# A change to a kernel

A Trainium2 kernel in raw Bass. Each change is traced through the code before it is run; then its result is given, and at the end why.

## The inputs

From the reference program:

~~~python
D_MODEL = 1024
BATCH = 1
SEQ = 128
DEPTH = 2
DEC_BATCH = 1
DEC_SEQ = 1024
PAST_LEN = 128
GRID_W = 64
EPS = 1e-6
N_BRANCH = 3
FN_WIDTH = D_MODEL // 4
FN_GROUPS = 4
POOL_WINDOWS = (2, 4, 8, 16)
POOL_WIDTH = D_MODEL // 4
POOL_GC = POOL_WIDTH // len(POOL_WINDOWS)
N_HEADS = 8
QK_NOPE = D_MODEL // 16
QK_ROPE = D_MODEL // 32
V_DIM = D_MODEL // 16
Q_RANK = D_MODEL // 4
KV_RANK = D_MODEL // 8
ATT_WIDTH = N_HEADS * V_DIM
ROPE_THETA = 10000.0
Q_BLOCK = 128
IN_SIZES = (FN_WIDTH, FN_WIDTH, POOL_WIDTH, POOL_WIDTH, Q_RANK, KV_RANK, QK_ROPE, ATT_WIDTH, N_BRANCH * D_MODEL)
IN_WIDTH = sum(IN_SIZES)
kernel_name = "hybrid_fourier_pool_mla_diffusion_step"
_drawn_inputs = setup_inputs
def setup_inputs(seed: int = 0) -> dict:
    key = jax.random.key(seed)
    ks = jax.random.split(key, 24)
    f32 = jnp.float32
    def nrm(k, shape, s):
        return jax.random.normal(k, shape, f32) * s
    return {
        'x_prompt': nrm(ks[0], (BATCH, SEQ, D_MODEL), 1.0),
        'x_sample': nrm(ks[1], (DEC_BATCH, DEC_SEQ, D_MODEL), 1.0),
        'cache_ckv': nrm(ks[2], (DEC_BATCH, DEPTH, PAST_LEN, KV_RANK), 1.0),
        'cache_krope': nrm(ks[3], (DEC_BATCH, DEPTH, PAST_LEN, QK_ROPE), 1.0),
        'c': nrm(ks[4], (DEC_BATCH, D_MODEL), 1.0),
        'c_ctx': nrm(ks[5], (D_MODEL,), 1.0),
        'norm_g': 1.0 + nrm(ks[6], (DEPTH, D_MODEL), 0.02),
        'w_mod': nrm(ks[7], (DEPTH, D_MODEL, 3 * D_MODEL), 0.5 * D_MODEL ** -0.5),
        'b_mod': nrm(ks[8], (DEPTH, 3 * D_MODEL), 0.01),
        'w_in': nrm(ks[9], (DEPTH, D_MODEL, IN_WIDTH), D_MODEL ** -0.5),
        'pool_w': nrm(ks[10], (DEPTH, len(POOL_WINDOWS), POOL_GC, POOL_GC), POOL_GC ** -0.5),
        'pool_scale': 1.0 + nrm(ks[11], (DEPTH, POOL_WIDTH), 0.02),
        'q_norm_g': 1.0 + nrm(ks[12], (DEPTH, Q_RANK), 0.02),
        'w_q_up': nrm(ks[13], (DEPTH, Q_RANK, N_HEADS * (QK_NOPE + QK_ROPE)), Q_RANK ** -0.5),
        'kv_norm_g': 1.0 + nrm(ks[14], (DEPTH, KV_RANK), 0.02),
        'w_kv_up': nrm(ks[15], (DEPTH, KV_RANK, N_HEADS * (QK_NOPE + V_DIM)), KV_RANK ** -0.5),
        'w_br_a': nrm(ks[16], (DEPTH, FN_WIDTH, D_MODEL), FN_WIDTH ** -0.5),
        'w_br_b': nrm(ks[17], (DEPTH, POOL_WIDTH, D_MODEL), POOL_WIDTH ** -0.5),
        'w_br_c': nrm(ks[18], (DEPTH, ATT_WIDTH, D_MODEL), ATT_WIDTH ** -0.5),
        'w_out': nrm(ks[19], (DEPTH, D_MODEL, D_MODEL), D_MODEL ** -0.5),
        'final_norm_g': 1.0 + nrm(ks[20], (D_MODEL,), 0.02),
    }
def setup_inputs(seed=0):
    import zlib
    import numpy as np
    out = dict(_drawn_inputs(seed))
    spreads = {}
    factors = {'cache_ckv': 8.0,
     'cache_krope': 8.0,
     'norm_g': 2.944,
     'b_mod': 3.979,
     'pool_scale': 8.0,
     'q_norm_g': 8.0,
     'w_q_up': 2.746,
     'kv_norm_g': 2.918,
     'final_norm_g': 2.947}
    for name, (base, spread) in spreads.items():
        noise = np.random.default_rng([zlib.crc32(name.encode()), seed]).standard_normal(out[name].shape)
        drawn = base * np.exp(spread * noise) if base else spread * noise
        out[name] = __import__('jax').numpy.asarray(drawn.astype(out[name].dtype))
    for name, factor in factors.items():
        out[name] = (out[name] * factor).astype(out[name].dtype)
    return out
~~~

## The kernel

This version passes the check below. Parts that the changes do not touch are left out, as marked.

~~~python
import numpy as np
from concourse import mybir
from concourse.alu_op_type import AluOpType as ALU
F32 = mybir.dt.float32
F32R = mybir.dt.float32r
ACT = mybir.ActivationFunctionType
AX = mybir.AxisListType
P = 128
D = 1024
DEPTH = 2
SEQ = 128
LAT = 1024
PAST = 128
TOK = LAT + SEQ
TT = TOK // P
KF = D // P
CH = 384
NCH = TOK // CH
CT = CH // P
HEADS = 8
NOPE, ROPE, VDIM = 64, 32, 64
QR, KVR = 256, 128
KEYS = LAT + PAST + SEQ
KS = KEYS // P
EPS = 1e-6
GRID_W = 64
WINDOWS = (2, 4, 8, 16)
COL_AIN, COL_AZ, COL_BIN, COL_BZ, COL_Q, COL_KV, COL_CZ, COL_G = 0, 256, 512, 768, 1024, 1280, 1440, 1952
LATENT = QR + KVR + 32
TOK_UNITS = tuple((COL_AIN + P * i, P) for i in range(2)) + tuple((COL_Q + P * i, min(P, LATENT - P * i)) for i in range(4))
FEAT_COLS = tuple(COL_BIN + P * i for i in range(2)) + tuple(COL_AZ + P * i for i in range(2)) \
    + tuple(COL_BZ + P * i for i in range(2)) + tuple(COL_CZ + P * i for i in range(4))
PAD = 8
SAMPLE0, PROMPT0, POOLW = PAD, PAD + LAT + 2 * PAD, LAT + SEQ + 4 * PAD
KVW = 224
def make_tables():
    n = np.arange(P)
    def cs(r, length, scale):
        ang = 2 * np.pi * ((n[:, None] * (8 * n[None, :] + r)) % length) / length if length == LAT \
            else 2 * np.pi * ((n[:, None] * n[None, :]) % length) / length
        return np.cos(ang) * scale, np.sin(ang) * scale
# ... lines 42 to 69 left out
    sign = np.tile(np.r_[-np.ones(8), np.ones(8)], 2)
# ... lines 71 to 86 left out
def bank_plan():
    phases = []
    def add(layer, name, first, banks, count):
        phases.append(((layer, name), first, banks, count))
# ... lines 91 to 94 left out
    for l in range(DEPTH):
# ... lines 96 to 101 left out
        add(l, "chan", 0, 6, 6)
        add(l, "attn", 6, 2, len(attention_items()))
        add(l, "score", 0, 5, HEADS * (3 * TT - 2))
        add(l, "mixed", 5, 1, HEADS * GROUPS)
        add(l, "gate", 0, 3, 3 * 3 * KF)
# ... lines 107 to 122 left out
GATE_ROWS = 17
BRANCH_TILES = ((0, 2), (2, 4), (4, 8))
LATER = [(0, m) for m in range(16, 24)] + [(l, m) for l in range(1, DEPTH) for m in range(24)]
OUT_COLS = ((0, 256), (256, 640), (640, 1024))
OUT_TILES = ((4, 6), (0, 3), (3, 6))
OUT_DEST = (0, 1, 2, 3, 4, 5, 0, 1)
NORM_IN_OUT = {5: (0, 0, 3), 6: (0, 3, 6), 7: (0, 6, 8)}
NORM_IN_ROWS = {1: 1, 4: 2}
def later(u):
    units = 3 * KF - 2
    return range(len(LATER) * min(u, units) // units, len(LATER) * min(u + 1, units) // units)
def later_item(n):
    n0 = later(GATE_ROWS)[0]
    return ("later", n) if n < n0 else ("last", n - n0)
TILES = HEADS * TT
GROUPS = 5
K_CHUNKS = ((0, 512), (512, 768), (768, 1280))
K_PLACES = (0, 512, 0)
def parts(m):
    return 1 if m % TT == 8 else 3
def score_item(m, c):
    h, j = divmod(m, TT)
    return h * (3 * TT - 2) + 3 * j + c
STEPS = TILES + 3
PE_STEP = (("turn", 0), ("score", 0), ("mix", 0), ("turn", 1), ("score", 1), ("mix", 1),
           ("turn", 2), ("score", 2), ("mix", 2))
DVE_STEP = (("beside", 0), ("unmix", 0), ("low", 0), ("sum", 0), ("max", 0), ("low", 1),
            ("max", 1), ("low", 2))
GATE_STEPS = (TILES - TT + 2, TILES - TT + 4)
BESIDE_STEPS = (1, 2, 3, 4, 5, 6)
def mix_slots(s):
    slots = [None, None, None]
    h, j = divmod(s, TT)
    if j in (3, 5, 7) and h < HEADS:
        slots[1], slots[2] = (h, (j - 3) // 2, (0, 1)), (h, (j - 3) // 2, (2, 3, 4))
    if j in (4, 6, 8) and h < HEADS:
        slots = [(h, (j - 4) // 2, (5,)), (h, (j - 4) // 2, (6, 7)), (h, (j - 4) // 2, (8,))]
    if h and j == 0:
        slots[1], slots[2] = (h - 1, 3, (0, 1)), (h - 1, 3, (2, 3, 4))
    if h and j == 1:
        slots = [(h - 1, 3, (5,)), (h - 1, 3, (6, 7)), (h - 1, 3, (8,))]
    if h and j == 2:
        slots[1] = (h - 1, 4, (0,))
    return slots
VALUE_PARTS = ((0, 9), (9, 10))
def new_values(s):
    h, j = divmod(s, TT)
    return (h // 2, j - 1) if h % 2 == 0 and 0 < h < HEADS and j in (1, 2) else None
def turned(m, c):
    if not 0 <= m < TILES:
        return None
    if parts(m) == 3:
        return c
    return 0 if c == 2 else None
def mixed_in(s):
    for slot in mix_slots(s):
        if slot and (slot[2][-1] == 8 or slot[1] == 4):
            return slot[:2]
    return None
def beside(s):
    h, j = divmod(s, TT)
    if j in BESIDE_STEPS and h + 1 < HEADS:
        n = BESIDE_STEPS.index(j)
        return [("qk"[n // 3], h + 1, n % 3)]
    return []
def attention_items():
    order = [(kind, 0, i) for kind in "kq" for i in range(3)]
    for s in range(STEPS):
        if 1 <= s <= TILES:
            order += [("t", s - 1, g) for g in range(parts(s - 1))]
        order += beside(s)
    return {key: n for n, key in enumerate(order)}
def hybrid_step(nc, x_prompt, x_sample, cache_ckv, cache_krope, c, c_ctx, norm_g, w_mod, b_mod, w_in,
                pool_w, pool_scale, q_norm_g, w_q_up, kv_norm_g, w_kv_up, w_br_a, w_br_b, w_br_c,
                w_out, final_norm_g, tab, y_prompt, y_sample, new_ckv, new_krope, park_hi, park_lo, rows_mid):
    plan = bank_plan()
    base = 16512
    class Region:
        def __init__(self, start, size):
            self.at, self.end = start, start + size
        def put(self, name, shape, dt=F32):
            t = nc.alloc_sbuf_tensor_at(name, [P] + shape, dt, offset=self.at)
            self.at += (4 * int(np.prod(shape)) + 31) // 32 * 32
            assert self.at <= self.end, name
            return t
# ... lines 208 to 213 left out
    def region(name):
        return Region(*starts[name])
# ... lines 216 to 227 left out
    XB = r.put("branch_high_ab", [2, TOK], F32R)
# ... lines 229 to 256 left out
    BR = region("br").put("branch", [KF, TOK])
    BS = region("br").put("branch_split", [KF, TOK], F32R)
# ... lines 259 to 266 left out
    XH = r.put("xn_high", [KF, TOK], F32R)
    XL = r.put("xn_low", [KF, TOK], F32R)
    r = region("xy")
    qhatT = r.put("qhatT", [2, TOK], F32R)
    V = r.put("values", [KS, HEADS * VDIM])
# ... lines 272 to 278 left out
    XR = r.put("spectrum", [2, 2, 6, P])
    H = region("r2").put("rows", [TT, D])
    Y = region("r2").put("merged", [KF, TOK])
# ... lines 282 to 288 left out
    PT = r.put("probsT", [2, 2, 9, 2 * P], F32R)
# ... lines 290 to 292 left out
    U = r.put("dft_u", [8, 256])
# ... lines 294 to 322 left out
    PS = nc.alloc_psum_tensor("ps", [P, 8, 512], F32)
    sems = {}
    def S(name):
        if name not in sems:
            sems[name] = nc.alloc_semaphore(name)
        return sems[name]
# ... lines 329 to 331 left out
    SMALL = 16 * 13
    attn = attention_items()
    def item(l, phase, n):
        first, banks, start = plan[(l, phase)]
        return first + n % banks, start[n % banks] + n // banks
    def pe_takes(pe, l, phase, n):
        b, use = item(l, phase, n)
        if use:
            pe.wait_ge(bank_free[b], use)
        return b
    def filled(eng, l, phase, n):
        b, use = item(l, phase, n)
        eng.wait_ge(bank_full[b], use + 1)
        return b
    def read_out(eng, l, phase, n):
        b, use = item(l, phase, n)
        eng.wait_ge(bank_free[b], use + 1)
    units = []
    unit_at = {}
    def unit(key, srcs, split, release):
        unit_at[key] = len(units)
        units.append((srcs, split, release))
# ... lines 354 to 357 left out
    def split_unit(key, srcs, dest, release):
        nonlocal n_split
        unit(key, srcs, n_split, None)
        split_plan.append((unit_at[key], dest, last_in.get(dest)))
        last_in[dest] = release
        n_split += 1
    def wcols(w, l, c0, width=P):
        return w[l].rearrange("(k p) n -> p k n", p=P)[:, :, c0:c0 + width]
# ... lines 366 to 393 left out
    def split_dest(d):
        if d >= 6:
            return wlat[:, :, :, P * (d - 6):min(P * (d - 5), LATENT)]
        return bs[:, 4 + d if d < 2 else d - 2]
    def head_columns(h):
        u, c0 = h % 2, h * (NOPE + ROPE)
        yield wq[:, u, :, 0:NOPE + ROPE], wq_low[:, u, :, 0:NOPE + ROPE], wq_raw[:, :, c0:c0 + NOPE + ROPE]
        for a2 in range(2):
            cols = slice(NOPE + ROPE + 16 * a2, NOPE + ROPE + 16 * a2 + 16)
            src = wq_raw[:, :, c0 + NOPE + 16 * a2:c0 + NOPE + 16 * a2 + 16]
            yield (wq[:, u, :, cols].rearrange("p k (f e) -> p k f e", e=8),
                   wq_low[:, u, :, cols].rearrange("p k (f e) -> p k f e", e=8),
                   src.rearrange("p k (f e) -> p k f e", e=8)[:, :, ::-1, :])
    def raw_unit(n):
        if n in in_place:
            return ws_raw[:, in_place[n], 1]
        return raw[:, n % 4, :, 0:units[n][0][0][2].shape[-1]]
    split_no = {u: k for k, (u, _, _) in enumerate(split_plan)}
    split_k = {key: split_no[n] for key, n in unit_at.items() if n in split_no}
    def turned_place(m, gg, part):
        h, j = divmod(m, TT)
        if j == 8:
            return PTp[:, part:part + 1, :]
        return PT[:, (j // 2) % 2, part, 3 * gg:3 * gg + 3, (j % 2) * P:(j % 2) * P + P]
    def pair_values(pair, k0, k1):
        return V[:, k0:k1, pair * P:(pair + 1) * P].rearrange("p k (h v) -> p k h v", h=2)
    def sums_place(m):
        j = m % TT
        return rinvTp[:] if j == 8 else rinvT[:, (j // 2) % 2, (j % 2) * P:(j % 2) * P + P]
    def arrived(eng, n):
        eng.wait_ge(raw_in[n % 4], arrived_at[n])
    def load_units(sp, lo, hi):
        for n in range(lo, hi):
            srcs = units[n][0]
            if n >= 4:
                _, k, release = units[n - 4]
                if k is not None:
                    sp.wait_ge(S("split_low"), k + 1)
                elif len(release) == 1:
                    sp.wait_ge(S("mod_sum"), release[0])
                else:
                    filled(sp, *release)
            for k0, k1, src in srcs:
                sp.dma_start(raw_unit(n)[:, k0:k1, :], src).then_inc(raw_in[n % 4], 16)
    def load_branch(sp, l, u):
        b3, j = divmod(u, KF)
        k0, k1 = BRANCH_TILES[b3]
        sp.dma_start(wbr[:, u % 2, 0:k1 - k0, :], wcols((w_br_a, w_br_b, w_br_c)[b3], l, j * P))\
            .then_inc(S(f"branch_in{u % 2}"), 16)
    def branch_high(k):
        return XB[:, k % 2, :] if k < 4 else BS[:, k - 4, :]
    def rows_arrived(eng, ch, times):
        eng.wait_ge(S(f"rows_in{ch}"), 16 * CT * times)
    def low_done(eng, n):
        eng.wait_ge(S("xn_low_even"), (n + 1) // 2)
        if n // 2:
            eng.wait_ge(S("xn_low_odd"), n // 2)
    Y_PIECES = [(ch, j) for ch in range(NCH) for j in range(KF - 1)] + [(ch, KF - 1) for ch in range(NCH)]
    def y_low_done(eng, l, ch):
        eng.wait_ge(S("y_low"), NCH * KF * l + (18, 22, 24)[ch])
    def cond_parts(c):
        return [(0, 0, CH)] if (c + 1) * CH <= LAT else [(0, 0, LAT - c * CH), (1, LAT - c * CH, CH)]
# ... lines 456 to 458 left out
    def _(sp):
# ... lines 460 to 467 left out
        def load_rows(t):
            sp.dma_start(H[:, t, :], xs[:, t, :] if t < 8 else x_prompt[0]).then_inc(S(f"rows_in{t // CT}"), 16)
# ... lines 470 to 481 left out
        for l in range(DEPTH):
# ... lines 483 to 498 left out
            if l:
                for dst, src in ((q_scale, "q_scale"), (pool_mat, "vec_zero")):
                    sp.dma_start(dst[:], tab[src]).then_inc(S("const_in"), 16)
            sp.wait_ge(S("const_in"), 48 + 32 * l)
            for g in range(4):
                o = 64 * (g % 2)
                sp.dma_start(pool_mat[o:o + 64, g // 2, o:o + 64], pool_w[l, g]).then_inc(S("small_in"), 16)
            load_units(sp, unit_at[("feat", l, 2)], unit_at[("feat", l, 9)] + 1)
            sp.wait_ge(S("lat_ready"), l + 1)
            sp.dma_start(new_ckv[0, l], kvk[:, 9, 0:KVR]).then_inc(S("stored"), 16)
            sp.dma_start(new_krope[0, l], kvk[:, 9, KVR:KVR + ROPE]).then_inc(S("stored"), 16)
            sp.wait_ge(S("parked"), 16 * 6 * (l + 1))
            filled(sp, l, "feat", 29)
            sp.dma_start(seq_dft[:], tab["seq_dft"]).then_inc(S("dft_in"), 16)
            sp.dma_start(chan_dft[:], tab["chan_dft"]).then_inc(S("dft_in"), 16)
            filled(sp, l, "attn", attn[("k", HEADS - 1, 2)])
            load_units(sp, unit_at[("gate", l, 0)], unit_at[("gate", l, 1)] + 1)
            for u in range(2):
                load_branch(sp, l, u)
            def back(full, parked, k0, k1, name, ch=None):
                sl = slice(0, TOK) if ch is None else slice(ch * CH, (ch + 1) * CH)
                sp.dma_start(full[:, k0:k1, sl].bitcast(F32), parked[:, k0:k1, sl]).then_inc(S(name), 16)
            filled(sp, l, "score", (HEADS - 1) * (3 * TT - 2) - 1)
            sp.wait_ge(S("v_ready"), HEADS * (l + 1))
            back(XH, park_hi, 0, KF, "xn_high_back")
            back(XL, park_lo, 3, 4, "xn_back")
            filled(sp, l, "score", HEADS * (3 * TT - 2) - 1)
            back(XL, park_lo, 0, 3, "xn_back")
            back(XL, park_lo, 4, 6, "xn_back")
            filled(sp, l, "attn", attn[("t", TILES - 2, 2)])
            for ch in range(NCH):
                back(XL, park_lo, 6, KF, f"xn_back{ch}", ch)
            at_unit = unit_at[("gate", l, 1)] + 1
            filled(sp, l, "mixed", HEADS * GROUPS - 1)
            for u in range(2, 3 * KF):
# ... lines 534 to 536 left out
                load_units(sp, at_unit, unit_at[("gate", l, u)] + 1)
                at_unit = max(at_unit, unit_at[("gate", l, u)] + 1)
            filled(sp, l, "branch", 3 * (3 * KF - 3) + 2)
            load_branch(sp, l, 3 * KF - 1)
# ... lines 541 to 564 left out
    def _(act):
        a = nc.scalar
        def split_high(key):
            k = split_k[key]
            n, dest, free_after = split_plan[k]
            arrived(act, n)
            if free_after:
                filled(act, *free_after)
            a.activation(split_dest(dest)[:, 0], raw_unit(n), ACT.Copy).then_inc(S("split_high"), 1)
        def squares(l, ch, out=xhat):
            if l and out is not xhat:
                act.wait_ge(S("rows_added"), 3 * TT * l)
            if l * NCH + ch:
                act.wait_ge(S("roots"), l * NCH + ch)
            for tt in range(CT):
                t = ch * CT + tt
                if tt and out is not xhat:
                    act.wait_ge(S("squares"), (l * NCH + ch) * CT + tt)
                if l == 0:
# ... lines 584 to 588 left out
        def roots(l, ch):
            act.wait_ge(S("mean_sq"), l * NCH + ch + 1)
            a.activation(root[:], ssq[:], ACT.Sqrt).then_inc(S("roots"), 1)
# ... lines 592 to 614 left out
        for l in range(DEPTH):
# ... lines 616 to 689 left out
            def exps(m, c):
                if c == 0:
                    act.wait_ge(S("negmax"), l * TILES + m + 1)
                    if m >= 2:
                        filled(act, l, "attn", attn[("t", m - 2, parts(m - 2) - 1)])
                n = score_item(m, c)
                b = filled(act, l, "score", n)
                w = CH if parts(m) == 3 else P
                a.activation((P0, P1)[m % 2][:, c * CH:c * CH + w], PS[:, b, 0:w], ACT.Exp,
                             bias=negmax[:, m % 2:m % 2 + 1], accum_out=partsum[:, m % 2, c:c + 1])\
                    .then_inc(bank_free[b], 1)
            def turned_high(m, gg):
                h, j = divmod(m, TT)
                b = filled(act, l, "attn", attn[("t", m, gg)])
                if m == 0 and gg == 0:
                    act.wait_ge(S("stored"), 32 * (l + 1))
                if gg == 0:
                    if j < 8 and h * 4 + j // 2 >= 2:
                        hh, gr = divmod(h * 4 + j // 2 - 2, 4)
                        filled(act, l, "mixed", hh * GROUPS + gr)
                    if j == 8 and h:
                        filled(act, l, "mixed", h * GROUPS - 1)
                n = parts(m)
                ins = a.activation(turned_place(m, gg, 0), PS[:, b, 0:n * P].rearrange("p (k c) -> p k c", k=n), ACT.Copy)
                if gg == n - 1:
                    if j < 8 and j % 2 == 0 and h * 4 + j // 2 >= 2:
                        hh, gr = divmod(h * 4 + j // 2 - 2, 4)
                        act.wait_ge(S("gated"), (l * HEADS + hh) * GROUPS + gr + 1)
                    if j == 8 and h:
# ... lines 719 to 721 left out
            def lift(hh, gr):
                G = hh * GROUPS + gr
                w = 2 * P if gr < 4 else P
                b = filled(act, l, "mixed", G)
                if l * HEADS * GROUPS + G:
                    act.wait_ge(S("gated"), l * HEADS * GROUPS + G)
                rows = slice(VDIM * (hh % 2), VDIM * (hh % 2) + VDIM)
                lows = slice(VDIM * (1 - hh % 2), VDIM * (1 - hh % 2) + VDIM)
                a.activation(mixed_out[rows, 0:w], PS[lows, b, 0:w], ACT.Copy).then_inc(S("lifted"), 1)
            def beside_high(kind, h, i):
                if kind == "q":
                    sl = slice(i * CH, (i + 1) * CH)
                    read_out(act, l, "attn", attn[(kind, h, i)])
                    if h >= 2 and i == 0:
                        filled(act, l, "score", (h - 1) * (3 * TT - 2) - 1)
                    a.activation(qT[:, h % 2, 0, sl], qtmp[:, i % 2, :], ACT.Copy).then_inc(S("q_high"), 1)
                elif kind == "k":
                    b = filled(act, l, "attn", attn[(kind, h, i)])
                    c0, c1 = K_CHUNKS[i]
                    o = K_PLACES[i]
                    act.wait_ge(S("q_low"), (l * HEADS + h) * 3 + (3 if h else 0))
                    if i == 2:
                        act.wait_ge(S("k_low"), (l * HEADS + h) * 3 + 1)
                    elif l * HEADS + h:
                        act.wait_ge(S("k_low"), (l * HEADS + h) * 3)
                    a.activation(ktmp[0:NOPE, o:o + c1 - c0], PS[0:NOPE, b, 0:c1 - c0], ACT.Copy).then_inc(bank_free[b], 1)
            def values_high(pair, part):
                k0, k1 = VALUE_PARTS[part]
                if pair:
                    filled(act, l, "mixed", 2 * pair * GROUPS - 2 + part)
                else:
                    for n in (KS - 2, KS - 1):
                        read_out(act, l, "val", n)
                    filled(act, l, "seq", 11)
                a.activation(vh[:, k0:k1, 0:4:3, :], pair_values(pair, k0, k1), ACT.Copy).then_inc(S("v_high"), 1)
            for i in range(3):
# ... lines 758 to 762 left out
            for s in range(STEPS):
                if s and mixed_in(s - 1):
                    lift(*mixed_in(s - 1))
                for c in range(3):
                    if turned(s - 1, c) is not None:
                        turned_high(s - 1, turned(s - 1, c))
                    if s < TILES and c < parts(s):
                        exps(s, c)
                    if c == 0 and s:
                        for it in beside(s - 1):
                            if it[0] == "q":
                                beside_high(*it)
                for it in beside(s):
                    if it[0] == "k":
                        beside_high(*it)
                if new_values(s):
                    values_high(*new_values(s))
# ... lines 780 to 782 left out
            def branch_tile_high(k):
                a.activation(branch_high(k), BR[:, k, :], ACT.Copy).then_inc(S("br_high"), 1)
            def branch_weights_high(u):
                k0, k1 = BRANCH_TILES[u // KF]
                act.wait_ge(S(f"branch_in{u % 2}"), 16 * (l * 3 * KF // 2 + u // 2 + 1))
                a.activation(wbr_high[:, u % 2, 0:k1 - k0, :], wbr[:, u % 2, 0:k1 - k0, :], ACT.Copy)\
                    .then_inc(S("wbr_high"), 1)
            act.wait_ge(S("q_low"), HEADS * 3 * (l + 1))
            branch_tile_high(0)
            branch_tile_high(1)
            branch_weights_high(0)
            def y_high(ch, j):
                sl = slice(ch * CH, (ch + 1) * CH)
                if ch == 0 and j == 0:
                    act.wait_ge(S("y_sum"), 48 * l + 45)
                if j == KF - 1:
                    act.wait_ge(S("y_sum"), 48 * l + 45 + ch + 1)
                a.activation(XH[:, j, sl], Y[:, j, sl], ACT.Copy).then_inc(S("y_high"), 1)
# ... lines 801 to 849 left out
    def _(pool):
        g = nc.gpsimd
        def split_low(key):
            k = split_k[key]
            n, dest, _ = split_plan[k]
            pool.wait_ge(S("split_high"), k + 1)
            d = split_dest(dest)
            g.tensor_tensor(d[:, 1], raw_unit(n), d[:, 0].bitcast(F32), ALU.subtract).then_inc(S("split_low"), 1)
        def norm_low(l, ch, f0=0, f1=KF):
            for f in range(f0 + f0 % 2, f1, 2):
                n = l * NCH * KF + ch * KF + f
                pool.wait_ge(S("xn_high"), n + 1)
                sl = slice(ch * CH, (ch + 1) * CH)
                g.tensor_tensor(XL[:, f, sl], vtmp[:, (ch * KF + f) % 3, :], XH[:, f, sl].bitcast(F32),
                                ALU.subtract).then_inc(S("xn_low_even"), 1)
# ... lines 865 to 868 left out
        for l in range(DEPTH):
# ... lines 870 to 904 left out
            def own_done():
                for name, value in done.items():
                    if value:
                        pool.wait_ge(S(name), value)
            def values_low(pair, part):
                own_done()
                done["v_ready"] += 1
                pool.wait_ge(S("v_high"), l * HEADS + 2 * pair + part + 1)
                k0, k1 = VALUE_PARTS[part]
                g.tensor_tensor(vh[:, k0:k1, 1:3, :], pair_values(pair, k0, k1), vh[:, k0:k1, 0:4:3, :].bitcast(F32),
                                ALU.subtract).then_inc(S("v_ready"), 1)
            def q_low(h, i):
                own_done()
                done["q_low"] += 1
                pool.wait_ge(S("q_high"), (l * HEADS + h) * 3 + i + 1)
                sl = slice(i * CH, (i + 1) * CH)
                g.tensor_tensor(qT[:, h % 2, 1, sl], qtmp[:, i % 2, :], qT[:, h % 2, 0, sl].bitcast(F32), ALU.subtract)\
                    .then_inc(S("q_low"), 1)
            def k_split(h, i):
                own_done()
                n = (l * HEADS + h) * 3 + i
                done["k_low"] = n + 1
                read_out(pool, l, "attn", attn[("k", h, i)])
                c0, c1 = K_CHUNKS[i]
                x = ktmp[0:NOPE, K_PLACES[i]:K_PLACES[i] + c1 - c0]
                g.tensor_copy(kT[0:NOPE, h % 2, 0, c0:c1], x).then_inc(S("k_high"), 1)
                pool.wait_ge(S("k_high"), n + 1)
                g.tensor_tensor(kT[0:NOPE, h % 2, 1, c0:c1], x, kT[0:NOPE, h % 2, 0, c0:c1].bitcast(F32), ALU.subtract)\
                    .then_inc(S("k_low"), 1)
            def gated(hh, gr):
                own_done()
                done["gated"] += 1
                G = hh * GROUPS + gr
# ... lines 938 to 947 left out
            def head_weights(h):
                own_done()
                done["wq_ready"] = l * HEADS + h + 1
                filled(pool, l, "attn", attn[("q", h - 2, 2)])
                for hi, lo, src in head_columns(h):
                    ins = g.tensor_copy(hi, src)
                ins.then_inc(S("wq_high"), 1)
                pool.wait_ge(S("wq_high"), l * HEADS + h + 1)
                for hi, lo, src in head_columns(h):
                    ins = g.tensor_tensor(lo, src, hi.bitcast(F32), ALU.subtract)
                ins.then_inc(S("wq_ready"), 1)
# ... lines 959 to 992 left out
            def branch_weights_low(u):
                k0, k1 = BRANCH_TILES[u // KF]
                pool.wait_ge(S("wbr_high"), l * 3 * KF + u + 1)
                g.tensor_tensor(wbr_low[:, u % 2, 0:k1 - k0, :], wbr[:, u % 2, 0:k1 - k0, :],
                                wbr_high[:, u % 2, 0:k1 - k0, :].bitcast(F32), ALU.subtract).then_inc(S("wbr_low"), 1)
            def merged(u, ch):
                q = 3 * (u - KF) + ch
                sl = slice(ch * CH, (ch + 1) * CH)
                read_out(pool, l, "branch", 3 * u + ch)
                if u < 2 * KF:
                    read_out(pool, l, "branch", 3 * (u - KF) + ch)
                else:
                    pool.wait_ge(S("y_sum"), 48 * l + q - 23)
                g.tensor_tensor(Y[:, u % KF, sl], Y[:, u % KF, sl], prod[:, q % 2, :], ALU.add).then_inc(S("y_sum"), 1)
# ... lines 1007 to 1035 left out
    def _(dve):
        v = nc.vector
        def norm_factors(l, ch):
            gch = l * NCH + ch
            dve.wait_ge(S("squares"), CT * (gch + 1))
            v.tensor_scalar(ssq[:], ssq[:], 1.0 / D, EPS, ALU.mult, ALU.add).then_inc(S("mean_sq"), 1)
            dve.wait_ge(S("roots"), gch + 1)
            v.reciprocal(rinv[:], root[:]).then_inc(S("rinv"), 1)
            dve.wait_ge(S("rinv"), gch + 1)
        def norm_rows(ch):
            for tt in range(CT):
                v.tensor_scalar(xhat[:, tt, :], H[:, ch * CT + tt, :], rinv[:, tt:tt + 1], None, ALU.mult)\
                    .then_inc(S("xhat"), 1)
        def final_rows(ch):
            norm_factors(DEPTH, ch)
            if ch == 0:
                dve.wait_ge(S("final_in"), 16)
            for tt in range(CT):
                t = ch * CT + tt
                v.scalar_tensor_tensor(H[:, t, :], H[:, t, :], rinv[:, tt:tt + 1], finalB[:], ALU.mult,
                                       ALU.mult).then_inc(S("y_rows"), 1)
        def norm_dve(l, ch, f0=0, f1=KF):
            for f in range(f0, f1):
                n = ch * KF + f
                read_out(dve, l, "norm", n)
                if l and f == 0:
                    filled(dve, l - 1, "out", 2 * TT + ch * CT + CT - 1)
                sl = slice(ch * CH, (ch + 1) * CH)
                v.tensor_copy(XH[:, f, sl], vtmp[:, n % 3, :]).then_inc(S("xn_high"), 1)
                if f % 2:
                    dve.wait_ge(S("xn_high"), l * NCH * KF + n + 1)
                    v.tensor_tensor(XL[:, f, sl], vtmp[:, n % 3, :], XH[:, f, sl].bitcast(F32), ALU.subtract)\
                        .then_inc(S("xn_low_odd"), 1)
        def later_modulation(n):
            l, m = LATER[n]
            b = filled(dve, 0, *later_item(n))
            if n:
                dve.wait_ge(S("mod_ready"), n)
            v.tensor_reduce(mod_pair[:], PS[:, b, 0:2 * P].rearrange("p (c m) -> p c m", c=2), AX.X, ALU.add)\
                .then_inc(bank_free[b], 1)
            read_out(dve, 0, *later_item(n))
            v.tensor_tensor(modT[:, l % 2, m, :], mod_pair[:], vecT[:, 24 * l + m:24 * l + m + 1].broadcast_to([P, 2]),
                            ALU.add).then_inc(S("mod_ready"), 1)
        def mod_products(n):
            nu = unit_at[("later", n)]
            arrived(dve, nu)
            for k in range(KF):
                for cond in range(2):
                    acc = mod_sums[:, n % 2, cond, :]
                    w = raw[:, nu % 4, k, :]
                    if k == 0:
                        v.tensor_scalar(acc, w, silu_c[:, k, cond:cond + 1], None, ALU.mult).then_inc(S("mod_sum"), 1)
                    else:
                        dve.wait_ge(S("mod_sum"), 16 * n + 2 * k + cond - 1)
                        v.scalar_tensor_tensor(acc, w, silu_c[:, k, cond:cond + 1], acc, ALU.mult, ALU.add)\
                            .then_inc(S("mod_sum"), 1)
        def scales(l):
            for cond in range(2):
                ins = v.scalar_tensor_tensor(scaleT[:, :, cond], modT[:, l % 2, 8:16, cond], 1.0,
                                             vecT[:, 48 + 8 * l:56 + 8 * l], ALU.add, ALU.mult)
            ins.then_inc(S("scale_ready"), 1)
# ... lines 1097 to 1111 left out
        for l in range(DEPTH):
# ... lines 1113 to 1221 left out
                    ins = v.tensor_tensor(lo, src, hi.bitcast(F32), ALU.subtract)
                ins.then_inc(S("wq_ready"), 1)
            for n in range(4):
                b = filled(dve, l, "turn", 10 + n)
                w = min(CH, KEYS - CH * n)
                sl = slice(CH * n, CH * n + w)
                dve.wait_ge(S("kr_high"), 4 * l + n + 1)
                v.tensor_tensor(kT[NOPE:, 0, 1, sl], PS[NOPE:, b, 0:w], kT[NOPE:, 0, 0, sl].bitcast(F32), ALU.subtract)\
                    .then_inc(bank_free[b], 1)
            def query_values(h, i):
                b = filled(dve, l, "attn", attn[("q", h, i)])
                n = (l * HEADS + h) * 3 + i
                if n > 1:
                    dve.wait_ge(S("q_low"), n - 1 if i else n)
                if i == 0:
                    dve.wait_ge(S("k_low"), (l * HEADS + h) * 3 + (0 if h else 3))
                sl = slice(i * CH, (i + 1) * CH)
                v.tensor_tensor(qtmp[:, i % 2, :], PS[:, b, 0:CH], q_scale[:, sl], ALU.mult).then_inc(bank_free[b], 1)
            for n in range(6):
                kt, part = n // 3, n % 3
                b = filled(dve, l, "chan", n)
                z = BR[:, kt, 0:LAT].rearrange("p (m r) -> p r m", r=8)
                pb = PS[:, b, :].rearrange("p (r m) -> p r m", r=4)
                if part == 0:
                    ins = v.tensor_tensor(z[:, 0:4, :], pb, z[:, 0:4, :], ALU.mult)
                elif part == 1:
                    v.tensor_tensor(z[:, 4, :], pb[:, 0, :], z[:, 4, :], ALU.mult)
                    for r3 in range(3):
                        ins = v.tensor_tensor(z[:, 5 + r3, :], pb[:, 1 + r3, ::-1], z[:, 5 + r3, :], ALU.mult)
                else:
                    zp = BR[:, kt, LAT:TOK]
                    ins = v.tensor_tensor(zp, PS[:, b, 0:P], zp, ALU.mult)
                ins.then_inc(bank_free[b], 1)
            for i in range(3):
                query_values(0, i)
            def maxes(m, c):
                b = filled(dve, l, "score", score_item(m, c))
                w = CH if parts(m) == 3 else P
                v.tensor_reduce(partmax[:, m % 2, c:c + 1], PS[:, b, 0:w], AX.X, ALU.max).then_inc(S("partmax"), 1)
            def negmaxes(m):
                dve.wait_ge(S("partmax"), l * HEADS * (3 * TT - 2) + score_item(m, parts(m) - 1) + 1)
                if m >= 2:
                    read_out(dve, l, "score", score_item(m - 2, parts(m - 2) - 1))
                v.tensor_reduce(negmax[:, m % 2:m % 2 + 1], partmax[:, m % 2, 0:parts(m)], AX.X, ALU.max, negate=True)\
                    .then_inc(S("negmax"), 1)
            def turned_low(m, gg):
                b = filled(dve, l, "attn", attn[("t", m, gg)])
                dve.wait_ge(S("pt_high"), l * HEADS * (3 * TT - 2) + score_item(m, gg) + 1)
                n = parts(m)
                v.tensor_tensor(turned_place(m, gg, 1), PS[:, b, 0:n * P].rearrange("p (k c) -> p k c", k=n),
                                turned_place(m, gg, 0).bitcast(F32), ALU.subtract).then_inc(bank_free[b], 1)
            def sum_inverses(m):
                read_out(dve, l, "score", score_item(m, parts(m) - 1))
                g = l * TILES + m
                v.tensor_reduce(rowsum[:, m % 2:m % 2 + 1], partsum[:, m % 2, 0:parts(m)], AX.X, ALU.add)\
                    .then_inc(S("rowsum"), 1)
                dve.wait_ge(S("rowsum"), g + 1)
                if m >= 2:
                    filled(dve, l, "attn", attn[("t", m - 2, parts(m - 2) - 1)])
                v.reciprocal(sum_inv[:, m % 2:m % 2 + 1], rowsum[:, m % 2:m % 2 + 1]).then_inc(S("sum_inv"), 1)
            def unmix(hh, gr):
                G = hh * GROUPS + gr
                g = l * HEADS * GROUPS + G
                w = 2 * P if gr < 4 else P
                b = filled(dve, l, "mixed", G)
                dve.wait_ge(S("lifted"), g + 1)
                rows = slice(VDIM * (hh % 2), VDIM * (hh % 2) + VDIM)
                v.tensor_tensor(mixed_out[rows, 0:w], PS[rows, b, 0:w], mixed_out[rows, 0:w], ALU.add)\
                    .then_inc(bank_free[b], 1)
            maxes(0, 0)
            maxes(0, 1)
            for s in range(STEPS):
                if s < TILES:
                    maxes(s, parts(s) - 1)
                    negmaxes(s)
                for what, c in DVE_STEP:
                    if what == "sum" and 1 <= s <= TILES:
                        sum_inverses(s - 1)
                    if what == "unmix" and s and mixed_in(s - 1):
                        unmix(*mixed_in(s - 1))
                    if what == "beside" and s:
                        for kind, hh, i in beside(s - 1):
                            if kind == "q":
                                query_values(hh, i)
                    if what == "max" and s + 1 < TILES and c < parts(s + 1) - 1:
                        maxes(s + 1, c)
                    if what == "low" and turned(s - 1, c) is not None:
                        turned_low(s - 1, turned(s - 1, c))
            unmix(*mixed_in(STEPS - 1))
            def split_low_beside(key):
                k = split_k[key]
                n, dest, _ = split_plan[k]
                dve.wait_ge(S("split_high"), k + 1)
                dve.wait_ge(S("split_low"), k)
                d = split_dest(dest)
                v.tensor_tensor(d[:, 1], raw_unit(n), d[:, 0].bitcast(F32), ALU.subtract).then_inc(S("split_low"), 1)
            def y_low(ch, j):
                sl = slice(ch * CH, (ch + 1) * CH)
                dve.wait_ge(S("y_high"), l * NCH * KF + Y_PIECES.index((ch, j)) + 1)
                v.tensor_tensor(XL[:, j, sl], Y[:, j, sl], XH[:, j, sl].bitcast(F32), ALU.subtract)\
                    .then_inc(S("y_low"), 1)
            def branch_tile_low(k):
                dve.wait_ge(S("br_high"), KF * l + k + 1)
                v.tensor_tensor(BS[:, k, :], BR[:, k, :], branch_high(k).bitcast(F32), ALU.subtract)\
                    .then_inc(S("br_low"), 1)
            def gated_product(u, ch):
                n = u * 3 + ch
                read_out(dve, l, "gate", n)
                b = filled(dve, l, "branch", n)
                if u < KF:
                    dst = Y[:, u, ch * CH:(ch + 1) * CH]
                else:
                    q = n - 3 * KF
                    if q >= 2:
                        dve.wait_ge(S("y_sum"), 48 * l + q - 1)
                    dst = prod[:, q % 2, :]
                v.tensor_tensor(dst, PS[:, b, 0:CH], sig[:, ch, :], ALU.mult).then_inc(bank_free[b], 1)
# ... lines 1339 to 1395 left out
    def _(pe):
        mm = nc.tensor.matmul
        def three_pass(out, wh, wl, xh, xl, first, last):
            mm(out, wh, xh, start=first, stop=False)
            mm(out, wh, xl, start=False, stop=False)
            return mm(out, wl, xh, start=False, stop=last)
        def mod_item(m):
            b = pe_takes(pe, 0, "mod", m)
            nu = unit_at[("mod", 0, m)]
            arrived(pe, nu)
            for k in range(KF):
                ins = mm(PS[0:2, b, 0:P], silu_c[:, k, :], raw[:, nu % 4, k, :], start=(k == 0), stop=(k == KF - 1))
            ins.then_inc(bank_full[b], 1)
        def mod_rows(n):
            b = pe_takes(pe, 0, *later_item(n))
            pe.wait_ge(S("mod_sum"), 16 * (n + 1))
            for cond in range(2):
                ins = nc.tensor.transpose(PS[:, b, cond * P:(cond + 1) * P], mod_sums[:, n % 2, cond, :], ident[:])
            ins.then_inc(bank_full[b], 1)
        def norm_turn(l, ch, f0, f1):
            if f0 == 0:
                pe.wait_ge(S("xhat"), 9 * l + CT * (ch + 1))
            for f in range(f0, f1):
                b = pe_takes(pe, l, "norm", ch * KF + f)
                for tt in range(CT):
                    ins = nc.tensor.transpose(PS[:, b, tt * P:(tt + 1) * P], xhat[:, tt, f * P:(f + 1) * P], ident[:])
                ins.then_inc(bank_full[b], 1)
# ... lines 1423 to 1434 left out
        for l in range(DEPTH):
# ... lines 1436 to 1449 left out
            def columns(phase, l, u, ch, n):
                b = pe_takes(pe, l, phase, n)
                sl = slice(ch * CH, (ch + 1) * CH)
                weights = split_dest(split_plan[split_k[(phase, l, u)]][1])
                for k in range(KF):
                    ins = three_pass(PS[:, b, 0:CH], weights[:, 0, k, :], weights[:, 1, k, :], XH[:, k, sl],
                                     XL[:, k, sl], k == 0, k == KF - 1)
                ins.then_inc(bank_full[b], 1)
            def pool_products():
                pe.wait_ge(S("small_in"), SMALL * (l + 1))
                for n in range(6):
                    kt, ch = n // 3, n % 3
                    pe.wait_ge(S("pooled"), 4 * l + 2 * kt + 2)
                    b = pe_takes(pe, l, "pool", n)
                    for cond, c0, c1 in cond_parts(ch):
                        o = SAMPLE0 + ch * CH if cond == 0 else PROMPT0 - c0
                        ins = mm(PS[:, b, c0:c1], pool_mat[:, kt, :], binp[:, kt, o + c0:o + c1], start=True, stop=True)
                    ins.then_inc(bank_full[b], 1)
# ... lines 1468 to 1474 left out
            def turn_keys(first, c0):
                for n in range(4):
                    b = pe_takes(pe, l, "turn", first + n)
                    for s in range(3 * n, min(3 * n + 3, KS)):
                        ins = nc.tensor.transpose(PS[:, b, (s - 3 * n) * P:(s - 3 * n + 1) * P], kvk[:, s, c0:c0 + P], ident[:])
                    ins.then_inc(bank_full[b], 1)
# ... lines 1481 to 1535 left out
            for n in range(6):
# ... lines 1537 to 1549 left out
                ins.then_inc(bank_full[b], 1)
            def scores(m, c):
                h, j = divmod(m, TT)
                if j % CT == 0 and c == 0:
                    pe.wait_ge(S("q_low"), (l * HEADS + h) * 3 + j // CT + 1)
                if j == 0 and c == 0:
                    pe.wait_ge(S("k_low"), (l * HEADS + h) * 3 + 3)
                    for n in (range(10, 14) if h == 0 else ()):
                        read_out(pe, l, "turn", n)
                    if h == 1:
                        pe.wait_ge(S("kr_ready"), l + 1)
                u = h % 2
                qs = slice(j * P, (j + 1) * P)
                ks = slice(9 * P, 10 * P) if j == 8 else slice(c * CH, (c + 1) * CH)
                b = pe_takes(pe, l, "score", score_item(m, c))
                three_pass(PS[:, b, 0:P if j == 8 else CH], qT[:, u, 0, qs], qT[:, u, 1, qs], kT[:, u, 0, ks],
                           kT[:, u, 1, ks], True, True).then_inc(bank_full[b], 1)
            def turn(m, gg):
                read_out(pe, l, "score", score_item(m, gg))
                b = pe_takes(pe, l, "attn", attn[("t", m, gg)])
                for q in range(parts(m)):
                    ins = nc.tensor.transpose(PS[:, b, q * P:(q + 1) * P],
                                              (P0, P1)[m % 2][:, (3 * gg + q) * P:(3 * gg + q + 1) * P], ident[:])
                if gg == parts(m) - 1:
                    pe.wait_ge(S("sum_inv"), l * TILES + m + 1)
                    ins = nc.tensor.transpose(PS[:, b, CH:CH + P], sum_inv[:, m % 2:m % 2 + 1].broadcast_to([P, P]), ident[:])
                ins.then_inc(bank_full[b], 1)
            def mix(hh, gr, kts):
                G = hh * GROUPS + gr
# ... lines 1579 to 1584 left out
                for kt in kts:
                    if kt % 3 == 0:
                        for j in ((2 * gr, 2 * gr + 1) if gr < 4 else (8,)):
                            read_out(pe, l, "attn", attn[("t", hh * TT + j, kt // 3)])
                    if gr < 4:
                        sl, xh, xl = kt, PT[:, gr % 2, 0, kt, :], PT[:, gr % 2, 1, kt, :]
                    else:
                        sl, xh, xl = 9, PTp[:, 0, :], PTp[:, 1, :]
                    last = kt == 8 or gr == 4
                    vhl = vh[:, sl, 2 * (hh % 2):2 * (hh % 2) + 2, :].rearrange("p a v -> p (a v)")
                    mm(PS[:, b, 0:w], vhl, xh, start=(kt == 0 or gr == 4), stop=False)
                    ins = mm(PS[:, b, 0:w], vhl, xl, start=False, stop=last)
                if last:
# ... lines 1598 to 1600 left out
            for c in range(3):
                scores(0, c)
            def gate_high(ch):
                if ch == 0:
                    pe.wait_ge(S("split_low"), split_k[("gate", l, 0)] + 1)
                    pe.wait_ge(S("xn_high_back"), 16 * (l + 1))
                b = pe_takes(pe, l, "gate", ch)
                for part in range(2):
                    for k in range(KF):
                        mm(PS[:, b, 0:CH], bs[:, 4, part, k, :], XH[:, k, ch * CH:(ch + 1) * CH],
                           start=(part == 0 and k == 0), stop=False)
            def gate_low(ch):
                b = item(l, "gate", ch)[0]
                for k in range(KF):
                    ins = mm(PS[:, b, 0:CH], bs[:, 4, 0, k, :], XL[:, k, ch * CH:(ch + 1) * CH], start=False,
                             stop=(k == KF - 1))
                ins.then_inc(bank_full[b], 1)
            for s in range(STEPS):
                if s > TILES:
                    gate_high(s - TILES)
                for what, c in PE_STEP:
                    if s == TILES and (what, c) == ("mix", 1):
                        gate_high(0)
                    if what == "score" and s + 1 < TILES and c < parts(s + 1):
                        scores(s + 1, c)
                    if what == "turn" and turned(s - 1, c) is not None:
                        turn(s - 1, turned(s - 1, c))
                    if what == "mix" and mix_slots(s)[c]:
                        mix(*mix_slots(s)[c])
                for it in beside(s):
                    beside_pe(*it)
            def gate_rows(n):
                cond, hf = n // 2, n % 2
                if n == 0:
                    pe.wait_ge(S("mod_ready"), 8 if l == 0 else len(LATER))
                b = pe_takes(pe, l, "gbc", n)
                for q in range(4):
                    f = 16 + 4 * hf + q
                    ins = nc.tensor.transpose(PS[:, b, q * P:(q + 1) * P],
                                              modT[:, l % 2, f, cond:cond + 1].broadcast_to([P, P]), ident[:])
                ins.then_inc(bank_full[b], 1)
# ... lines 1642 to 1668 left out
            for p in range(3):
                pe.wait_ge(S("split_low"), split_k[("out", l, (1, 4, 7)[p])] + 1)
                w = bs[:, OUT_TILES[p][0]:OUT_TILES[p][1]]
                for t in range(TT):
# ... lines 1673 to 1680 left out
                    if l + 1 < DEPTH and p == 2 and t in NORM_IN_OUT:
                        norm_turn(l + 1, *NORM_IN_OUT[t])
    block_cm.__exit__(None, None, None)
_INS = ["x_prompt", "x_sample", "cache_ckv", "cache_krope", "c", "c_ctx", "norm_g", "w_mod", "b_mod", "w_in",
        "pool_w", "pool_scale", "q_norm_g", "w_q_up", "kv_norm_g", "w_kv_up", "w_br_a", "w_br_b", "w_br_c",
        "w_out", "final_norm_g"]
_OUTS = [(1, SEQ, D), (1, LAT, D), (1, DEPTH, SEQ, KVR), (1, DEPTH, SEQ, ROPE)]
def kernel(**inputs):
# ... lines 1689 to 1694 left out
    for name in _INS:
        a = _np.ascontiguousarray(inputs[name])
        arrays[f"in_{name}"] = a
        args.append(nc.dram_tensor(f"in_{name}", a.shape, _mybir.dt.from_np(a.dtype), kind="ExternalInput").ap())
    for name, a in make_tables().items():
        a = _np.ascontiguousarray(a, dtype=_np.float32)
        arrays[f"tab_{name}"] = a
        tab[name] = nc.dram_tensor(f"tab_{name}", a.shape, _mybir.dt.float32, kind="ExternalInput").ap()
    outs = [nc.dram_tensor(f"out_{i}", s, _mybir.dt.float32, kind="ExternalOutput").ap() for i, s in enumerate(_OUTS)]
    park = [nc.dram_tensor(n, s, _mybir.dt.float32).ap()
# ... lines 1705 to 1709 left out
~~~

## The check

Each version is built for the chip and then run in the instruction-level simulator with its race detector on. The run must end, and the outputs must be finite and agree with the reference within bounds. A version can fail by a data race, a semaphore race, a deadlock, NaN or inf, wrong values, a read of memory that it has not written, or a refusal by the build. The simulator fills memory that was never written with NaN and refuses most reads of bytes that still belong to an earlier tile.

## Change 1, to the kernel above

~~~diff
--- before.py
+++ after.py
@@ -150,6 +150,23 @@
             ("max", 1), ("low", 2))
 GATE_STEPS = (TILES - TT + 2, TILES - TT + 4)
 BESIDE_STEPS = (1, 2, 3, 4, 5, 6)
+def score_slot(s, c):
+    h, j = divmod(s, TT)
+    if j < TT - 2:
+        return s + 1, c
+    m = (h + 1) * TT
+    slots = [(m - 1, 0), (m, 0), (m, 1)] if j == TT - 2 else [(m, 2), None, None]
+    return slots[c] if slots[c] and slots[c][0] < TILES else None
+def max_slots(s):
+    h, j = divmod(s, TT)
+    m = (h + 1) * TT
+    if j == TT - 2:
+        slots = [(s, 2), (m - 1, 0), (m, 0)]
+    elif j == TT - 1:
+        slots = [None, (m, 1), (m, 2)]
+    else:
+        slots = [(s, 2) if j or not s else None, (s + 1, 0), (s + 1, 1)]
+    return [it if it and it[0] < TILES else None for it in slots]
 def mix_slots(s):
     slots = [None, None, None]
     h, j = divmod(s, TT)
@@ -183,7 +200,7 @@
     h, j = divmod(s, TT)
     if j in BESIDE_STEPS and h + 1 < HEADS:
         n = BESIDE_STEPS.index(j)
-        return [("qk"[n // 3], h + 1, n % 3)]
+        return [("kq"[n // 3], h + 1, n % 3)]
     return []
 def attention_items():
     order = [(kind, 0, i) for kind in "kq" for i in range(3)]
@@ -511,7 +528,7 @@
             filled(sp, l, "feat", 29)
             sp.dma_start(seq_dft[:], tab["seq_dft"]).then_inc(S("dft_in"), 16)
             sp.dma_start(chan_dft[:], tab["chan_dft"]).then_inc(S("dft_in"), 16)
-            filled(sp, l, "attn", attn[("k", HEADS - 1, 2)])
+            filled(sp, l, "attn", attn[("q", HEADS - 1, 2)])
             load_units(sp, unit_at[("gate", l, 0)], unit_at[("gate", l, 1)] + 1)
             for u in range(2):
                 load_branch(sp, l, u)
@@ -739,7 +756,7 @@
                     b = filled(act, l, "attn", attn[(kind, h, i)])
                     c0, c1 = K_CHUNKS[i]
                     o = K_PLACES[i]
-                    act.wait_ge(S("q_low"), (l * HEADS + h) * 3 + (3 if h else 0))
+                    act.wait_ge(S("q_low"), (l * HEADS + h) * 3)
                     if i == 2:
                         act.wait_ge(S("k_low"), (l * HEADS + h) * 3 + 1)
                     elif l * HEADS + h:
@@ -1234,7 +1251,7 @@
                 if n > 1:
                     dve.wait_ge(S("q_low"), n - 1 if i else n)
                 if i == 0:
-                    dve.wait_ge(S("k_low"), (l * HEADS + h) * 3 + (0 if h else 3))
+                    dve.wait_ge(S("k_low"), (l * HEADS + h) * 3 + 3)
                 sl = slice(i * CH, (i + 1) * CH)
                 v.tensor_tensor(qtmp[:, i % 2, :], PS[:, b, 0:CH], q_scale[:, sl], ALU.mult).then_inc(bank_free[b], 1)
             for n in range(6):
@@ -1291,8 +1308,9 @@
             maxes(0, 0)
             maxes(0, 1)
             for s in range(STEPS):
+                if max_slots(s)[0]:
+                    maxes(*max_slots(s)[0])
                 if s < TILES:
-                    maxes(s, parts(s) - 1)
                     negmaxes(s)
                 for what, c in DVE_STEP:
                     if what == "sum" and 1 <= s <= TILES:
@@ -1303,8 +1321,8 @@
                         for kind, hh, i in beside(s - 1):
                             if kind == "q":
                                 query_values(hh, i)
-                    if what == "max" and s + 1 < TILES and c < parts(s + 1) - 1:
-                        maxes(s + 1, c)
+                    if what == "max" and max_slots(s)[1 + c]:
+                        maxes(*max_slots(s)[1 + c])
                     if what == "low" and turned(s - 1, c) is not None:
                         turned_low(s - 1, turned(s - 1, c))
             unmix(*mixed_in(STEPS - 1))
@@ -1621,8 +1639,8 @@
                 for what, c in PE_STEP:
                     if s == TILES and (what, c) == ("mix", 1):
                         gate_high(0)
-                    if what == "score" and s + 1 < TILES and c < parts(s + 1):
-                        scores(s + 1, c)
+                    if what == "score" and score_slot(s, c):
+                        scores(*score_slot(s, c))
                     if what == "turn" and turned(s - 1, c) is not None:
                         turn(s - 1, turned(s - 1, c))
                     if what == "mix" and mix_slots(s)[c]:
~~~

### Trace

1. The hunks in order.
- New `score_slot(s, c)` and `max_slots(s)`: tables that choose which score tile PE issues and which score tile DVE max-reduces in a step. They concern score banks 0 to 4, `bank_full`, `bank_free`, `partmax`.
- `beside`: "qk" becomes "kq", so k pieces of head h+1 come at j = 1, 2, 3 and q pieces at j = 4, 5, 6. This reorders the attn items on banks 6 and 7.
- SP: the wait before `load_units` for gate moves from the last k item to the last q item.
- ACT `beside_high`, k arm: the `q_low` wait loses its `+ 3 if h`.
- DVE `query_values`: the `k_low` wait becomes `+ 3` for every head.
- DVE loop: the first max comes from `max_slots(s)[0]`, outside `if s < TILES`; the "max" slots come from `max_slots(s)[1 + c]`.
- PE loop: `scores(*score_slot(s, c))` replaces the call guarded by `s + 1 < TILES and c < parts(s + 1)`.

2. Does the score order stay in item order? TT = 9 and a head has 25 items. At s = 0: tile 1, items 3, 4, 5. At s = 6: tile 7, items 21, 22, 23. At s = 7, m = 9: slots (8,0), (9,0), (9,1), items 24, 25, 26. At s = 8: (9,2), item 27, then None. At s = 9, j = 0: tile 10, items 28 to 30. The order is monotone, so banks are used in turn. Item 26 (bank 1) needs item 21 freed by `exps(7, 0)`, which ACT runs in its step 7, after `negmax` 8. DVE gives that at the head of step 7 from (7,2). No circular wait arises here.

3. Do the DVE maxima follow the same order? s = 0: (0,2), (1,0), (1,1). s = 7: (7,2), (8,0), (9,0). s = 8: None, (9,1), (9,2). s = 9, j = 0: first slot None, since `(s, 2) if j or not s`, then (10,0), (10,1). The counts of `partmax` thus match `score_item(m, parts(m) - 1) + 1`: for m = 9 that is 28, reached at the end of step 8, before `negmaxes(9)`. `maxes(9, 0)` in step 7 writes `partmax[:, 1, 0]`, the slot of tile 7. `negmaxes(7)` read it earlier, and before this write DVE waits in `turned_low(6, 1)` for a `pt_high` count that ACT raises behind `exps(7, 0)`, which waited for `negmax` 8. For s = 72 to 74 the list is filtered by `it[0] < TILES`, so DVE takes nothing beyond tile 71.

4. Do the k pieces overwrite a live `kT`? Head h's k pieces are issued during head h-1, steps 1 to 3, and go into `kT[.., h % 2]`, last read by scores of head h-2. PE issued those scores by step 7 of head h-2, before the k matmul. The skill's TensorE page says matmuls start and complete in program order. The pool's write follows `read_out(pool, l, "attn", attn[("k", h, i)])`, which follows ACT's `filled` on that matmul. That chain orders the overwrite after the old reads.

5. Does the weaker `q_low` wait expose `qtmp` or `ktmp`? ACT waits `q_low` >= (8l+h)*3, meaning all q pieces of head h-1, and the q of head h now waits `k_low` >= (8l+h)*3 + 3. Whether or not the two buffers share bytes, use alternates k, q, k, q. For h = 0 both values equal the earlier ones. `scores(9, 0)` at s = 7 needs `k_low` of 3 pieces and `q_low` of 1 piece of head 1. DVE produces q piece 0 in step 5 and ACT raises it in step 5, so that closes. The pool's calling loop and `beside_pe` lie in lines left out.

6. The SP wait on ("q", 7, 2) is now the later of the two, issued at s = 6*9 + 6 = 60, ahead of the gate splits from s = 65 (`GATE_STEPS`) and the gate matmuls from s = 72. Harmless.

7. What does `score_slot` return at the tail? STEPS = 75, so s runs to 74. s = 70: h = 7, j = 7, m = 72: (71,0) stays; (72,0) and (72,1) are cut by `slots[c][0] < TILES`. s = 71: (72,2) is cut. s = 72: divmod gives h = 8, j = 0, and `if j < TT - 2: return s + 1, c` returns (73, c) with no TILES test. The tuple is truthy, so `if what == "score" and score_slot(s, c)` calls `scores(73, 0)`, `scores(73, 1)`, `scores(73, 2)`. The removed condition `s + 1 < TILES` was the guard.

8. Do these surplus scores stop PE? For m = 73, h = 8, j = 1, so there are no `q_low` or `k_low` waits. `score_item(73, c)` = 8*25 + 3 + c = 203, 204, 205, against a planned count of 200. With 5 banks from 0, `item` gives bank 3 use start+40, bank 4 use start+40, bank 0 use start+41. The first two waits are met when ACT frees items 198 and 199, and two unplanned increments land on `bank_full[3]` and `bank_full[4]`.

Between c = 1 and c = 2, PE_STEP has ("mix", 1), and `if s == TILES and (what, c) == ("mix", 1): gate_high(0)` issues gate item 0. The gate phase is `add(l, "gate", 0, 3, ...)`, so this is bank 0, next after the 40 score uses, since attn sits on 6 to 7 and mixed on 5. `gate_high` increments no semaphore; only `gate_low(ch)` raises `bank_full`.

Then `scores(73, 2)` waits `bank_free[0] >= start + 41`. The score exps give 40 releases. The 41st would be the release of gate item 0 by its reader, which needs `bank_full[0]` from `gate_low(0)`. The printed loop calls only `gate_high`, so `gate_low(0)` stands behind it on the same PE queue. PE waits on something only PE can later cause.

9. Does this rest on unseen counting in `bank_plan`? The start values are left out, but `item` uses `start[n % banks] + n // banks`, so item 205 needs 41 releases since the phase began, while 200 items give 40 on bank 0. There is also an independent stop: s = 74 gives m = 75, j = 3, and `scores(75, 0)` waits `q_low` >= (0*8 + 8)*3 + 2 = 26 in layer 0. Layer 0 makes 24, and more need layer 1's PE work behind this wait.

10. Could a data race come first? `scores(73, 0)` reads head slot 0 of `qT` and `kT` after SP has been let go by `filled(sp, l, "score", HEADS * (3 * TT - 2) - 1)` to bring `XL` back. If `XL` pieces 0:3 or 4:6 share bytes with `qT` or `kT`, the DMA and these reads are unordered. The regions are in lines left out, so this remains possible and not shown.

11. Weighing: the reordering of k, q, scores and maxima holds for steps 0 to 71. The unguarded `return s + 1, c` at s = 72 blocks PE on every schedule in layer 0, on bank 0 and again on `q_low`. A race through overlaid memory at the same surplus scores is the lesser possibility. The forecast is a hang.

Verdict before the run: it deadlocks (chance of passing: 3 in 100).

### Result

The version failed with a data race.

~~~text
RaceCondition: Single-core race (core 0)
READ(kT_93) without proper synchronization with prior op WRITE(xn_high_89) that updates xn_high_back to 16, but this READ only waited on xn_high_back >= 0. The prior op is SDMA packets on HWDGE queue of SP (qSPDynamicHW) engines 0,1,2,3,4,5,6,7,8,9,10,11,12,13,14,15 (#78 on engine 0).
Prior Instruction I-255 :  SP DMACopy wait:S[v_ready]>=8 out=[dt.float32@xn_high_89_set:[[9216, 128], [1, 9216]]] in=[dt.float32@park_high_set:[[9216, 128], [1, 9216]]] queue=qSPDynamicHW mode=Copy oob_is_err=True cce_op=AluOpType.bypass single_packet=False ant_dge_precooked=True  update:S[xn_high_back]+=16
Current Instruction I-19481 :  PE Matmult wait:S[bank_free3]>=51 out=[dt.float32@ps_set+1536:[[4096, 128], [1, 384]]] in=[dt.float32r@kT_93_set:[[5120, 128], [1, 384]], dt.float32r@qT_94_set+128:[[4608, 128], [1, 128]]] start_tensor_calc=True stop_tensor_calc=False tile_size=(128, 128) tile_position=(0, 0) 
~~~

## Trying a fix

Step 7 found it: `score_slot(72, 0)` gives `scores(73, 0)`. Item 203 is bank 3 (`ps_set+1536`), `qT_94_set+128` is j = 1, and the `kT_93` bytes read are in head slot 0, where the `back(XH, ...)` write, not step 10's `XL`, overlays them. The `s + 1 < TILES` bound must return.

~~~diff
--- before.py
+++ after.py
@@ -154,5 +154,5 @@
     h, j = divmod(s, TT)
     if j < TT - 2:
-        return s + 1, c
+        return (s + 1, c) if s + 1 < TILES else None
     m = (h + 1) * TT
     slots = [(m - 1, 0), (m, 0), (m, 1)] if j == TT - 2 else [(m, 2), None, None]
~~~

With the bound, steps 72 to 74 issue no scores, so 200 items remain per layer and no head slot 0 read follows the `XH` write. Head 7 reads slot 1. `max_slots` already filters its tiles. Layer 0 ran through its planned scores before the report; what remains is a fault in its tail, in layer 1, or in the left-out pool loop. A pass is likely. Chance of passing: 92 in 100.

The patched version passed the check.

The pass confirms the bound: both layers finish with no report, so the check found no second fault (the patched version was not run on a chip). It cures the fault, because the surplus calls are never issued; it adds no wait and gives up no part of the reordering. `max_slots` needs no such mend, since its list is filtered by `it[0] < TILES`.

## Why change 1 failed

A read needs order against a DMA write of the same bytes. SP waits for score item 174, the last of head 6, and `v_ready` before `back(XH, ...)`; PE first waits on `xn_high_back` in `gate_high(0)`, after ("score", 0). The old caller's bound kept later even-head reads out.

On a chip nothing printed consumes that stray score, so the racing read alone may be harmless. The surplus scores after it would block PE by the code's counts (not run), so a chip would be harmed.

The trace in hindsight. Step 11 ranked the consequences of step 7's line wrongly. It put the hang first, though ("score", 0) at s = 72 precedes the first blocking wait, at ("score", 2). Step 10 took up the race but looked at "`XL` pieces 0:3 or 4:6" and at the wait on item 199, and left it "possible and not shown".

The printed code had nearer evidence. `back(XH, ...)` comes before those pieces, and its wait on the last score of head 6 points to bytes shared with an even head's slot. `gate_high` holds the only printed PE wait on `xn_high_back`, placed after the stray call.

Step 5 is also wrong where it says "ACT raises it": ACT raises `q_high` and Pool raises `q_low`. The hang of steps 8 and 9 was not run, but its counts hold. The patched version has neither fault, because both come from the same surplus calls.

To carry over. When a change moves a loop's bound test into a new slot function, evaluate every branch for the trips past the last item. If a surplus call appears, check each of its reads and writes against every conflicting access to the same bytes that no wait or explicit drain puts before or after it, a DMA's included, before ranking a later hang first.
